# Weight-split granularity raised from two blocks to four, with the raw, split-weight and scratch pools resized and the retention job's pacing adjusted

A Trainium2 kernel in Tile, reviewed for correctness before it was run.

## The reference

~~~python
import math
import jax
import jax.numpy as jnp
from jax import lax
import numpy as np
D_MODEL = 1024
BATCH = 1
SEQ = 512
DEPTH = 2
DEC_BATCH = 1
DEC_SEQ = 32
PAST_LEN = 256
CHUNK = 64
N_LEFT_CHUNKS = 8
N_BAND = N_LEFT_CHUNKS + 1
BAND_ROWS = N_LEFT_CHUNKS * CHUNK
HEAD_DIM = 64
N_HEADS_A = 8
W_A = N_HEADS_A * HEAD_DIM
REL_CLIP = 128
N_HEADS_B = 8
W_B = N_HEADS_B * HEAD_DIM
W_C = 512
N_BLOCKS_C = 8
BLOCK_C = W_C // N_BLOCKS_C
CONV_W = 4
LRU_C = 8.0
PLE_DIM = 256
N_BRANCH = 3
ROPE_BASE = 10000.0
ALPHA = (2 * DEPTH) ** 0.25
BETA = (8 * DEPTH) ** -0.25
LN_EPS = 1e-5
NEG_INF = -1e30
SPLITS = [W_A] * 4 + [W_B] * 4 + [W_C] * 2 + [D_MODEL] * 3
N_IN = sum(SPLITS)
kernel_name = 'hybrid_chunk_stream_encoder_step'
def split_cols(u):
    out = []
    off = 0
    for w in SPLITS:
        out.append(u[..., off:off + w])
        off += w
    return out
def layer_norm(x, g, b):
    xf = x.astype(jnp.float32)
    mu = jnp.mean(xf, -1, keepdims=True)
    var = jnp.mean(jnp.square(xf - mu), -1, keepdims=True)
    y = (xf - mu) * lax.rsqrt(var + LN_EPS) * g.astype(jnp.float32) + b.astype(jnp.float32)
    return y.astype(x.dtype)
def group_norm_heads(y, g):
    b, t, h, d = y.shape
    yf = y.astype(jnp.float32)
    mu = jnp.mean(yf, -1, keepdims=True)
    var = jnp.mean(jnp.square(yf - mu), -1, keepdims=True)
    out = ((yf - mu) * lax.rsqrt(var + LN_EPS)).reshape(b, t, h * d) * g.astype(jnp.float32)
    return out.astype(y.dtype)
def rope(x, pos):
    half = HEAD_DIM // 2
    inv = ROPE_BASE ** (-jnp.arange(half, dtype=jnp.float32) / half)
    ang = pos.astype(jnp.float32)[:, None] * inv[None, :]
    c = jnp.cos(ang)[:, None, :]
    s = jnp.sin(ang)[:, None, :]
    xf = x.astype(jnp.float32)
    x1, x2 = xf[..., :half], xf[..., half:]
    return jnp.concatenate([x1 * c - x2 * s, x1 * s + x2 * c], -1).astype(x.dtype)
def rel_bias(table, qpos, kpos):
    idx = jnp.clip(qpos[:, None] - kpos[None, :], -REL_CLIP, REL_CLIP) + REL_CLIP
    return table.astype(jnp.float32)[:, idx]
def band_attention_prompt(q, k, v, table):
    b, s, h, d = q.shape
    nc = s // CHUNK
    qc = q.reshape(b, nc, CHUNK, h, d) * (d ** -0.5)
    pad = ((0, 0), (N_LEFT_CHUNKS, 0), (0, 0), (0, 0), (0, 0))
    kp = jnp.pad(k.reshape(b, nc, CHUNK, h, d), pad)
    vp = jnp.pad(v.reshape(b, nc, CHUNK, h, d), pad)
    scores = jnp.concatenate(
        [jnp.einsum('bcqhd,bckhd->bhcqk', qc, kp[:, o:o + nc]) for o in range(N_BAND)],
        axis=-1).astype(jnp.float32)
    qpos = N_LEFT_CHUNKS * CHUNK + jnp.arange(CHUNK)
    kpos = jnp.arange(N_BAND * CHUNK)
    scores = scores + rel_bias(table, qpos, kpos)[None, :, None]
    valid = (jnp.arange(nc)[:, None] + jnp.arange(N_BAND)[None, :]) >= N_LEFT_CHUNKS
    valid = jnp.repeat(valid, CHUNK, axis=1)
    scores = jnp.where(valid[None, None, :, None, :], scores, NEG_INF)
    probs = jax.nn.softmax(scores, axis=-1).astype(v.dtype)
    out = sum(jnp.einsum('bhcqk,bckhd->bcqhd', probs[..., o * CHUNK:(o + 1) * CHUNK], vp[:, o:o + nc])
              for o in range(N_BAND))
    return out.reshape(b, s, h, d)
def band_attention_sample(q, k, v, k_cache, v_cache, table):
    t = q.shape[1]
    c = k_cache.shape[1]
    d = q.shape[-1]
    keys = jnp.concatenate([k_cache.astype(k.dtype), k], axis=1)
    vals = jnp.concatenate([v_cache.astype(v.dtype), v], axis=1)
    qpos = PAST_LEN + jnp.arange(t)
    kpos = PAST_LEN - c + jnp.arange(c + t)
    scores = jnp.einsum('bqhd,bkhd->bhqk', q * (d ** -0.5), keys).astype(jnp.float32)
    scores = scores + rel_bias(table, qpos, kpos)[None]
    probs = jax.nn.softmax(scores, axis=-1).astype(v.dtype)
    return jnp.einsum('bhqk,bkhd->bqhd', probs, vals)
def retention(q, k, v, s0, blk):
    dt = q.dtype
    b, t, h, d = q.shape
    n = t // blk
    q = q.astype(jnp.float32).reshape(b, n, blk, h, d)
    k = k.astype(jnp.float32).reshape(b, n, blk, h, d)
    v = v.astype(jnp.float32).reshape(b, n, blk, h, d)
    log_g = jnp.log1p(-jnp.exp2(-5.0 - jnp.arange(h, dtype=jnp.float32)))
    i = jnp.arange(blk, dtype=jnp.float32)
    diff = i[:, None] - i[None, :]
    decay = jnp.where(diff >= 0, jnp.exp(log_g[:, None, None] * jnp.maximum(diff, 0.0)), 0.0)
    inner = jnp.einsum('bnihd,bnjhd->bnhij', q, k) * decay
    y_in = jnp.einsum('bnhij,bnjhe->bnihe', inner, v)
    zeta = jnp.exp(log_g[:, None] * (blk - 1.0 - i)[None, :])
    kv = jnp.einsum('bnjhd,bnjhe,hj->nbhde', k, v, zeta)
    g_blk = jnp.exp(log_g * blk)[None, :, None, None]
    def step(state, kv_n):
        return g_blk * state + kv_n, state
    s_final, s_prev = lax.scan(step, s0.astype(jnp.float32), kv)
    xi = jnp.exp(log_g[:, None] * (i + 1.0)[None, :])
    y_x = jnp.einsum('bnihd,nbhde,hi->bnihe', q, s_prev, xi)
    return (y_in + y_x).reshape(b, t, h, d).astype(dt), s_final.astype(s0.dtype)
def _lin_combine(e1, e2):
    a1, b1 = e1
    a2, b2 = e2
    return a1 * a2, a2 * b1 + b2
def rg_lru(xr, s_conv, s_lru, conv_w, conv_b, w_gate_a, b_gate_a, w_gate_x, b_gate_x, lru_lambda):
    b, t, w = xr.shape
    xpad = jnp.concatenate([s_conv.astype(xr.dtype), xr], axis=1)
    xc = conv_b + sum(xpad[:, j:j + t] * conv_w[j] for j in range(CONV_W))
    new_conv = xpad[:, t:].astype(s_conv.dtype)
    xb = xc.reshape(b, t, N_BLOCKS_C, BLOCK_C)
    r = jax.nn.sigmoid((jnp.einsum('btni,nij->btnj', xb, w_gate_a).reshape(b, t, w) + b_gate_a).astype(jnp.float32))
    ig = jax.nn.sigmoid((jnp.einsum('btni,nij->btnj', xb, w_gate_x).reshape(b, t, w) + b_gate_x).astype(jnp.float32))
    log_a = -LRU_C * r * jax.nn.softplus(-lru_lambda.astype(jnp.float32))
    a = jnp.exp(log_a)
    bx = jnp.sqrt(-jnp.expm1(2.0 * log_a)) * ig * xc.astype(jnp.float32)
    acc_a, acc_b = lax.associative_scan(_lin_combine, (a, bx), axis=1)
    h = acc_a * s_lru.astype(jnp.float32)[:, None, :] + acc_b
    return h.astype(xr.dtype), h[:, -1].astype(s_lru.dtype), new_conv
def layer(x, pe, pos, w_in, rel_table, gn_gain, conv_w, conv_b, w_gate_a, b_gate_a, w_gate_x, b_gate_x,
          lru_lambda, w_branch, w_out, ln_gain, ln_bias, w_ple, w_ple_gate,
          k_cache, v_cache, s_ret, s_conv, s_lru):
    b, t, _ = x.shape
    u = x @ w_in
    qa, ka, va, za, qb, kb, vb, zb, xr, zc, ga, gb, gc = split_cols(u)
    def heads(z):
        return z.reshape(b, t, -1, HEAD_DIM)
    qa, ka, va = heads(qa), heads(ka), heads(va)
    if k_cache is None:
        ya = band_attention_prompt(qa, ka, va, rel_table)
        rows = min(BAND_ROWS, t)
        new_k, new_v = ka[:, t - rows:], va[:, t - rows:]
        ret_blk = CHUNK
    else:
        ya = band_attention_sample(qa, ka, va, k_cache, v_cache, rel_table)
        new_k, new_v = ka, va
        ret_blk = t
    ya = ya.reshape(b, t, W_A) * jax.nn.silu(za)
    qb = rope(heads(qb), pos)
    kb = rope(heads(kb), pos) * (HEAD_DIM ** -0.5)
    yb, new_ret = retention(qb, kb, heads(vb), s_ret, ret_blk)
    yb = group_norm_heads(yb, gn_gain) * jax.nn.silu(zb)
    yc, new_lru, new_conv = rg_lru(xr, s_conv, s_lru, conv_w, conv_b, w_gate_a, b_gate_a,
                                   w_gate_x, b_gate_x, lru_lambda)
    yc = yc * jax.nn.silu(zc)
    merged = (jax.nn.sigmoid(ga) * (ya @ w_branch[0])
              + jax.nn.sigmoid(gb) * (yb @ w_branch[1])
              + jax.nn.sigmoid(gc) * (yc @ w_branch[2]))
    r = ALPHA * x + merged @ w_out
    r = r + jax.nn.sigmoid(r @ w_ple_gate) * (pe @ w_ple)
    return layer_norm(r, ln_gain, ln_bias), (new_k, new_v, new_ret, new_conv, new_lru)
def setup_inputs(seed: int = 0) -> dict:
    key = jax.random.key(seed)
    ks = iter(jax.random.split(key, 32))
    def nrm(shape, scale):
        return jax.random.normal(next(ks), shape, jnp.float32) * scale
    rows = min(BAND_ROWS, PAST_LEN)
    a0 = jax.random.uniform(next(ks), (DEPTH, W_C), jnp.float32, 0.9, 0.999)
    sig = a0 ** (1.0 / LRU_C)
    return {
        'x_prompt': nrm((BATCH, SEQ, D_MODEL), 1.0),
        'x_sample': nrm((DEC_BATCH, DEC_SEQ, D_MODEL), 1.0),
        'p_prompt': nrm((DEPTH, BATCH, SEQ, PLE_DIM), 1.0),
        'p_sample': nrm((DEPTH, DEC_BATCH, DEC_SEQ, PLE_DIM), 1.0),
        'cache_k_a': nrm((DEPTH, DEC_BATCH, rows, N_HEADS_A, HEAD_DIM), 1.0),
        'cache_v_a': nrm((DEPTH, DEC_BATCH, rows, N_HEADS_A, HEAD_DIM), 1.0),
        'state_ret': nrm((DEPTH, DEC_BATCH, N_HEADS_B, HEAD_DIM, HEAD_DIM), 0.5),
        'state_conv': nrm((DEPTH, DEC_BATCH, CONV_W - 1, W_C), 1.0),
        'state_lru': nrm((DEPTH, DEC_BATCH, W_C), 0.5),
        'w_in': nrm((DEPTH, D_MODEL, N_IN), D_MODEL ** -0.5),
        'rel_table': nrm((DEPTH, N_HEADS_A, 2 * REL_CLIP + 1), 0.5),
        'gn_gain': 1.0 + nrm((DEPTH, W_B), 0.1),
        'conv_w': nrm((DEPTH, CONV_W, W_C), CONV_W ** -0.5),
        'conv_b': nrm((DEPTH, W_C), 0.02),
        'w_gate_a': nrm((DEPTH, N_BLOCKS_C, BLOCK_C, BLOCK_C), BLOCK_C ** -0.5),
        'b_gate_a': nrm((DEPTH, W_C), 0.02),
        'w_gate_x': nrm((DEPTH, N_BLOCKS_C, BLOCK_C, BLOCK_C), BLOCK_C ** -0.5),
        'b_gate_x': nrm((DEPTH, W_C), 0.02),
        'lru_lambda': jnp.log(sig) - jnp.log1p(-sig),
        'w_branch': nrm((DEPTH, N_BRANCH, W_A, D_MODEL), (W_A ** -0.5) * BETA),
        'w_out': nrm((DEPTH, D_MODEL, D_MODEL), (D_MODEL ** -0.5) * BETA),
        'ln_gain': 1.0 + nrm((DEPTH, D_MODEL), 0.05),
        'ln_bias': nrm((DEPTH, D_MODEL), 0.02),
        'w_ple': nrm((DEPTH, PLE_DIM, D_MODEL), PLE_DIM ** -0.5),
        'w_ple_gate': nrm((DEPTH, D_MODEL, D_MODEL), D_MODEL ** -0.5),
    }
def reference(x_prompt, x_sample, p_prompt, p_sample, cache_k_a, cache_v_a, state_ret, state_conv,
              state_lru, w_in, rel_table, gn_gain, conv_w, conv_b, w_gate_a, b_gate_a, w_gate_x,
              b_gate_x, lru_lambda, w_branch, w_out, ln_gain, ln_bias, w_ple, w_ple_gate):
    bp, tp = x_prompt.shape[0], x_prompt.shape[1]
    ts = x_sample.shape[1]
    dt = x_prompt.dtype
    pos_p = jnp.arange(tp)
    pos_s = PAST_LEN + jnp.arange(ts)
    hp, hs = x_prompt, x_sample
    kp_l, vp_l, rp_l, cp_l, lp_l = [], [], [], [], []
    ks_l, vs_l, rs_l, cs_l, ls_l = [], [], [], [], []
    for l in range(DEPTH):
        wl = (w_in[l], rel_table[l], gn_gain[l], conv_w[l], conv_b[l], w_gate_a[l], b_gate_a[l],
              w_gate_x[l], b_gate_x[l], lru_lambda[l], w_branch[l], w_out[l], ln_gain[l], ln_bias[l],
              w_ple[l], w_ple_gate[l])
        hp, (k_p, v_p, r_p, c_p, s_p) = layer(
            hp, p_prompt[l], pos_p, *wl, None, None,
            jnp.zeros((bp, N_HEADS_B, HEAD_DIM, HEAD_DIM), dt),
            jnp.zeros((bp, CONV_W - 1, W_C), dt),
            jnp.zeros((bp, W_C), dt))
        hs, (k_s, v_s, r_s, c_s, s_s) = layer(
            hs, p_sample[l], pos_s, *wl, cache_k_a[l], cache_v_a[l],
            state_ret[l], state_conv[l], state_lru[l])
        kp_l.append(k_p); vp_l.append(v_p); rp_l.append(r_p); cp_l.append(c_p); lp_l.append(s_p)
        ks_l.append(k_s); vs_l.append(v_s); rs_l.append(r_s); cs_l.append(c_s); ls_l.append(s_s)
    return (hp, hs,
            jnp.stack(kp_l), jnp.stack(vp_l), jnp.stack(ks_l), jnp.stack(vs_l),
            jnp.stack(rp_l), jnp.stack(rs_l), jnp.stack(cp_l), jnp.stack(cs_l),
            jnp.stack(lp_l), jnp.stack(ls_l))
_drawn_inputs = setup_inputs
def setup_inputs(seed=0):
    import zlib
    import numpy as np
    out = dict(_drawn_inputs(seed))
    spreads = {}
    factors = {'cache_k_a': 8.0,
     'cache_v_a': 7.447,
     'rel_table': 8.0,
     'gn_gain': 7.822,
     'b_gate_a': 8.0,
     'b_gate_x': 7.785}
    for name, (base, spread) in spreads.items():
        noise = np.random.default_rng([zlib.crc32(name.encode()), seed]).standard_normal(out[name].shape)
        drawn = base * np.exp(spread * noise) if base else spread * noise
        out[name] = jnp.asarray(drawn.astype(out[name].dtype))
    for name, factor in factors.items():
        out[name] = (out[name] * factor).astype(out[name].dtype)
    return out
~~~

## The kernel before

This version passed the check below.

Parts that the change does not touch are left out, as marked.

~~~python
from contextlib import ExitStack
import numpy as np
import concourse.bass as bass
import concourse.tile as tile
from concourse import mybir
from concourse._compat import with_exitstack
F32 = mybir.dt.float32
F32R = mybir.dt.float32r
AF = mybir.ActivationFunctionType
ALU = mybir.AluOpType
MUL, ADD, SUB = ALU.mult, ALU.add, ALU.subtract
L = 2
D = 1024
NP, NS = 512, 32
N = NP + NS
H2 = N // 2
SPANS = ((0, 288), (288, N))
MM0 = 512 - SPANS[0][1]
TILES = ((0, 128), (128, 256), (256, 288), (288, 416), (416, N))
TILES_OF = ((0, 1, 2), (3, 4))
PAST = 256
HB = 64
ALPHA = float((2 * L) ** 0.25)
EPS = 1e-5
NEG = -1e30
BRANCH = {"A": 0, "B": 1, "C": 2}
COL0 = {"qa": 0, "ka": 512, "va": 1024, "za": 1536, "qb": 2048, "kb": 2560, "vb": 3072, "zb": 3584,
        "xr": 4096, "zc": 4608, "gA": 5120, "gB": 6144, "gC": 7168}
def layer_units():
    u = [[("pl", f)] for f in range(8)]
    u += [[("xr", 0), ("xr", 1)], [("wg", 0)], [("xr", 2)], [("xr", 3)]]
    u += [[("va", t)] for t in range(4)]
    for t in range(4):
# ... lines 34 to 39 left out
    u += [[(k, f)] for k in ("wo", "pg") for f in range(8)]
    return u
def blocks_of(kind):
    return 2 if kind == "pl" else 4 if kind[0] == "b" else 8
UNITS = layer_units()
BLOCKS = [(kind, t, k) for g in UNITS for k in range(blocks_of(g[0][0])) for kind, t in g]
NB = len(BLOCKS)
NCH = NB // 8
AT = {k: BLOCKS.index((k, 0, 0)) for k in ("xr", "wg", "pg")}
LEAD = 8
HELD = (6, 2)
WARM = 16
PACE = {
    "turn": 2, "tk": 1, "bc0": 3, "bc1": 4, "x": 5,
    "va0": 5, "va": 3, "step": 8, "attn_end": 9, "at1": 3, "at2": 2, "at3": 3, "sample": 11, "sa1": 4, "sa2": 4,
    "sa3": 3, "lt0": 2, "lt00": 8, "lt1": 8, "lt2": 5, "lt3": 3, "lru0": 3, "lru1": 3, "lru2": 1, "lru3": 3,
    "rope1": 6, "rope2": 5, "rope3": 3, "tok": 2, "kv": 4, "mu": 2, "mu2": 2, "dec": 2, "rs": 2, "y1": 3,
    "y2": 1, "y3": 1, "gn": 8, "gn1": 2, "gn2": 6, "gn3": 2}
VEC = {"va": 0, "tok": 0, "p0": 0, "p1": 0, "pt": 0, "kv": 0, "pv": 1, "yb": 0}
C_ID, C_O64, C_O1K, C_MK = 0, 128, 256, 384
C_COS, C_SIN = 512, 512 + N
C_XQ = C_SIN + N
C_XK = C_XQ + 4 * 128
C_G128, C_G32 = C_XK + 4 * 128, C_XK + 4 * 128 + 4
NC_ = C_G32 + 4
P_CW, P_CB, P_BA, P_BX, P_LAM, P_GN, P_LG, P_LB = 0, 16, 20, 24, 28, 32, 36, 44
P_SC, P_SL = 52, 64
P_S0 = 68
NPAR = P_S0 + 256
def constants():
    c = np.zeros((128, NC_), np.float32)
    c[:, C_ID:C_ID + 128] = np.eye(128)
    c[:64, C_O64:C_O64 + 64] = 1 / 64
    c[64:, C_O64 + 64:C_O64 + 128] = 1 / 64
    c[:, C_O1K:C_O1K + 128] = 1 / 1024
    inv = (np.float32(10000.0) ** (-np.arange(32, dtype=np.float32) / np.float32(32))).astype(np.float32)
    pos = np.concatenate([np.arange(NP), PAST + np.arange(NS)]).astype(np.float32)
    ang = (pos[None, :] * inv[:, None]).astype(np.float32).astype(np.float64)
    c[:, C_COS:C_COS + N] = np.tile(np.cos(ang), (4, 1))
    c[:, C_SIN:C_SIN + N] = np.concatenate([-np.sin(ang), np.sin(ang)] * 2)
    lg = np.log1p(-np.exp2(-5.0 - np.arange(8))).astype(np.float32).astype(np.float64)
    i = np.arange(128)
    c[:, C_MK:C_MK + 128] = i[None, :] >= i[:, None]
    for h in range(8):
        rows = slice(64 * (h % 2), 64 * (h % 2) + 64)
        p = h // 2
        c[rows, C_XQ + p * 128:C_XQ + (p + 1) * 128] = np.exp(lg[h] * (i + 1.0))[None]
        c[rows, C_XK + p * 128:C_XK + (p + 1) * 128] = np.exp(-lg[h] * (i + 1.0))[None]
        c[rows, C_G128 + p] = np.exp(lg[h] * 128.0)
        c[rows, C_G32 + p] = np.exp(lg[h] * 32.0)
    return c
def bc(ap, dims):
    return bass.AP(ap.tensor, ap.offset, [ap.ap[0], *dims])
@with_exitstack
def encoder(ctx: ExitStack, tc, xT, pT, W, RB, KC, VC, PAR, CST, LGB, o_y, o_k, o_v, o_rp, o_rs, o_cv, o_lr):
    nc = tc.nc
    V, S, G, T, Q = nc.vector, nc.scalar, nc.gpsimd, nc.tensor, nc.sync
    pool = lambda name, bufs, **k: ctx.enter_context(tc.tile_pool(name=name, bufs=bufs, **k))
    cp = pool("cp", 1)
    slab = pool("slab", 15)
    wr = pool("wr", 4)
    wp = pool("wp", LEAD // 2 + 3)
    tp_ = pool("tmp", 13)
    sm = pool("sm", 6)
    qs = pool("qs", 1)
    PS = bass.MemoryType.PSUM
    ps_mm = pool("ps_mm", 2, space=PS)
    ps_sc = pool("ps_sc", 2, space=PS)
    ps_tp = pool("ps_tp", 1, space=PS)
    ps_pv = pool("ps_pv", 1, space=PS)
    def sl(name, dt=F32, shape=(128, 4, N)):
        return slab.tile(list(shape), dt, tag="slab", name=name)
    def tmp(name, shape=(128, N)):
        return tp_.tile(list(shape), F32, tag="tmp", name=name)
    def psum(kind):
        if kind == "mm":
            return ps_mm.tile([128, 1024], F32, tag="mm", name="mm")
        return {"sc": ps_sc, "tp": ps_tp, "pv": ps_pv}[kind].tile([128, 512], F32, tag=kind, name=kind)
    cst = cp.tile([128, NC_], F32, name="cst")
    par = [cp.tile([128, NPAR], F32, name=f"par{l}") for l in range(L)]
    eps = cp.tile([128, 1], F32, name="eps")
    sp = cp.tile([128, 2, L, 4], F32, name="sp")
    zero = cp.tile([128, H2], F32R, name="zero")
    mhalf = cp.tile([128, 3], F32, name="mhalf")
    bst = cp.tile([128, L, 5, 3, 6], F32, name="bst")
    lnst = cp.tile([128, L, 2, 15], F32, name="lnst")
    warm = cp.tile([128, 1], F32, name="warm")
    o64 = cp.tile([128, 128], F32R, name="o64")
    ident = cst[:, C_ID:C_ID + 128]
    jobs = []
    clock = [0]
    def add(job, delay=1):
        jobs.append([job, clock[0] + delay])
    def tick():
        clock[0] += 1
        stream()
        for j in list(jobs):
            while j[1] <= clock[0]:
                d = next(j[0], None)
                if d is None:
                    jobs.remove(j)
                    break
                j[1] = clock[0] + d
    def need(env, key):
        while key not in env:
            assert jobs, key
            tick()
    raw, parts, held = {}, {}, {}
    at = {"load": 0, "split": 0, "use": 0, "more": 0}
    def load(pieces=1, between=lambda: None):
        c = at["load"]
        while c in held:
            c += 1
        if c < L * NCH:
            t = wr.tile([128, 8, 128], F32, tag="raw", name="raw")
            raw[c] = t
            for k in range(0, 8, 8 // pieces):
                Q.dma_start(out=t[:, k:k + 8 // pieces, :], in_=W[c // NCH, c % NCH, :, k:k + 8 // pieces, :])
                if k == 0:
                    between()
            at["load"] = c + 1
    def split(n, h, lo):
        t = raw[n // 8][:, n % 8:n % 8 + 2]
        S.copy(h, t)
        V.tensor_tensor(lo, t, h.bitcast(F32), SUB)
        parts[n // 2] = (h, lo)
    def hold(n):
        held[n // 8] = sl("held", F32R, (128, 2, 8, 128))
        return [[held[n // 8][:, i, k:k + 2] for i in range(2)] for k in range(0, 8, 2)]
    def stream(lead=LEAD):
        while at["split"] < L * NB and at["split"] <= at["use"] + at["more"] + lead:
            n = at["split"]
            kind, f, k = BLOCKS[n % NB]
            if n // 2 not in parts:
                if kind == "wg" or kind == "pg" and f >= HELD[n // NB]:
                    if n % 8 == 0:
                        at["hold"] = hold(n)
                    h, lo = at["hold"][n % 8 // 2]
                else:
                    h = wp.tile([128, 2, 128], F32R, tag="wh", name="wh")
                    lo = wp.tile([128, 2, 128], F32R, tag="wl", name="wl")
                split(n, h, lo)
                if n % 8 == 6:
                    load()
            at["split"] += 2
    def split_ahead(l):
        for c in range((l + 1) * NCH, (l + 1) * NCH + (AT["xr"] + 16) // 8):
            t = wr.tile([128, 8, 128], F32, tag="raw", name="raw")
            raw[c] = t
            Q.dma_start(out=t, in_=W[c // NCH, c % NCH])
            views = hold(8 * c)
            yield 8
            for i, v in enumerate(views):
                split(8 * c + 2 * i, *v)
                yield 3
    def block(ps, xh, xl, first, last, hfs=(0, 1), n=None):
        if n is None:
            n = at["use"]
            at["use"] += 1
        h, lo = parts[n // 2]
        for i, (w, x) in enumerate(((h, xh), (h, xl), (lo, xh))):
            for hf in hfs:
                a, b = SPANS[hf]
                T.matmul(ps[:, MM0 + a:MM0 + b], lhsT=w[:, n % 2, :], rhs=x[:, a:b],
                         start=first and i == 0, stop=last and i == 2)
    def copy(what, c=0):
        v = VEC[what]
        return V.tensor_copy if v == 1 or v == 2 and c % 2 else S.copy
    def hilo(h, lo, src):
        S.copy(h, src)
        V.tensor_tensor(lo, src, h.bitcast(F32), SUB)
    def busy(n):
        ps = psum("mm")
        for _ in range(n):
            T.matmul(ps[:, :H2], lhsT=zero[:, :128], rhs=zero, start=True, stop=True)
    st = {"xh": [sl("xh", F32R) for _ in range(2)], "xl": [sl("xl", F32R) for _ in range(2)]}
    x0 = [sl("x0") for _ in range(2)]
    ple_in = {}
    def ple_load(l):
        pr = sl("pr")
        ple_in[l] = (pr, sl("phl", F32R))
        for k in range(2):
            Q.dma_start(out=pr[:, k], in_=pT[l, :, k])
    def ple_split(l):
        pr, p2 = ple_in[l]
        for k in range(2):
            hilo(p2[:, k], p2[:, 2 + k], pr[:, k])
    V.memset(zero.bitcast(F32), 0.0)
    busy(WARM)
    V.memset(eps, EPS)
    V.memset(mhalf, -0.5)
    V.memset(lnst, 0.0)
    S.copy(warm, eps)
    load(2, lambda: ple_load(0))
    for k in range(0, 8, 2):
        if k < 6:
            load()
        Q.dma_start(out=x0[k // 4][:, k % 4:k % 4 + 2], in_=xT[:, k:k + 2])
    for l in range(L):
        Q.dma_start(out=par[l], in_=PAR[l])
    def decay_rates():
        t = tmp("rates", (128, 5, L, 4))
        lam, ng, e, z, acc = (t[:, i] for i in range(5))
        for l in range(L):
            V.tensor_copy(lam[:, l], par[l][:, P_LAM:P_LAM + 4])
        stt = V.scalar_tensor_tensor
        steps = [(V.tensor_scalar, ng, lam, -1.0, None, MUL), (V.tensor_tensor, z, lam, ng, ALU.max),
                 (S.activation, e, z, AF.Exp, 0.0, -1.0), (V.tensor_scalar, z, e, 2.0, None, ADD),
                 (V.reciprocal, z, z), (V.tensor_tensor, e, e, z, MUL), (V.tensor_tensor, z, e, e, MUL),
                 (V.tensor_scalar, acc, z, 1.0 / 17, None, MUL)]
        steps += [(stt, acc, acc, 1.0 / q, z, ADD, MUL) for q in (15, 13, 11, 9, 7, 5, 3)]
        steps += [(V.tensor_scalar, acc, acc, 1.0, 2.0, ADD, MUL), (V.tensor_tensor, acc, acc, e, MUL),
                  (stt, acc, ng, 0.0, acc, ALU.max, ADD), (V.tensor_scalar, sp[:, 0], acc, 4.0, None, MUL),
                  (V.tensor_scalar, sp[:, 1], acc, -8.0, None, MUL)]
        for f, *args in steps:
            yield 1
            f(*args)
    def layer(l, env, nxt):
        pa = par[l]
        def pcol(c, t):
            return pa[:, c + t:c + t + 1]
        def flip(dst, src, c0, rows, eng):
            tp = psum("tp")
            for t in range(4):
                T.transpose(tp[:rows, t * 128:(t + 1) * 128], src[:, t, c0:c0 + rows], ident)
            eng(dst, tp[:rows])
        def tok_steps(src, tok, toks, d):
            for c in range(5):
                flip(tok[:, c] if c < 4 else toks, src, c * 128, 128 if c < 4 else NS, copy("va" if src is env["VA"] else "tok", c))
                yield d
        def bias_loads(p):
            for j in range(2):
                b = tmp("bias", (128, 512))
                Q.dma_start(out=b, in_=RB[l, 2 * p + j])
                env["bias", p, j] = b
        def va_job():
            tok, toks = sl("vatok", shape=(128, 4, 512)), tmp("vatoks", (NS, 512))
            yield from tok_steps(env["VA"], tok, toks, PACE["va"])
            env["vatok"], env["vatoks"] = tok, toks
        def exps(x, sc, b):
            s = sm.tile([128, 4], F32, tag="sst", name="sst")
            V.tensor_tensor_reduce(out=x, in0=sc, in1=b, scale=-1.0, scalar=3e38, op0=ADD, op1=ALU.min,
                                   accum_out=s[:, 0:1])
            S.activation(x, x, AF.Exp, bias=s[:, 0:1], scale=-1.0, accum_out=s[:, 1:2])
            return x, s
        def norm(x, s):
            V.reciprocal(s[:, 2:3], s[:, 1:2])
            V.tensor_scalar(x, x, s[:, 2:3], None, MUL)
        def attn_job():
            while not all(k in env for k in ("vatok", "gates", ("K", 0))):
                yield 2
            env["ya"] = sl("ya")
# ... lines 292 to 294 left out
            for p in range(4):
                while ("K", p) not in env:
                    yield 2
                for j in range(2):
                    G.memset(env["bias", p, j][0:64, 448:512], NEG)
                for qs in ((0, 1), (2,), (3,)):
                    if qs[0] == 2 and p < 3:
                        bias_loads(p + 1)
                    add(attn_step(p, qs))
                    yield PACE["step"]
            yield PACE["attn_end"]
            flush()
# ... lines 307 to 310 left out
        def attn_step(p, qs):
# ... lines 312 to 316 left out
            for j in range(2):
                xs.append(tmp("sx", (128, 512)))
            for i in qs:
                n = (i + 1) * 128
# ... lines 321 to 336 left out
            for j in range(2):
                tp = psum("tp")
                for c in range(0, o, 128):
                    T.transpose(tp[:, c:c + 128], xs[j][:, c:c + 128], ident)
                copy("p%d" % j)(xs[j][:, :o], tp[:, :o])
                yield PACE["at3"]
            env["pvs"].append(lambda: attn_pv(p, qs, xs))
        def attn_pv(p, qs, xs):
# ... lines 345 to 356 left out
            if qs[-1] == 3:
                copy("pv")(env["ya"][:, p, :NP], pv)
        def sample_loads():
            t = sl("kvc", shape=(128, 4 * N))
# ... lines 361 to 364 left out
            V.tensor_copy(ks[:, :, PAST:], env["kn"])
            return ks, vc
        def sample_job():
            ks, vc = sample_loads()
            sb = [tmp("sb", (128, PAST + NS)) for _ in range(2)]
            for h in range(8):
                Q.dma_start(out=sb[h % 2][32 * (h // 2):32 * (h // 2) + 32],
                            in_=RB[l, h, 0:NS, 128:128 + PAST + NS])
            while "ya" not in env:
                yield 2
            yield PACE["sample"]
            xs = []
            for j in range(2):
                r = slice(64 * j, 64 * j + 64)
                sc = psum("sc")
                for p in range(4):
                    T.matmul(sc[32 * p:32 * p + 32, :PAST + NS], lhsT=env["qs"][r, p], rhs=ks[r, p],
                             tile_position=(64 * j, 32 * p))
                xs.append(exps(tmp("sx", (128, PAST + NS)), sc[:, :PAST + NS], sb[j]))
                yield PACE["sa1"]
            for x in xs:
# ... lines 386 to 388 left out
            for j in range(2):
                x = xs[j][0]
                tp = psum("tp")
                for kt in range(3):
                    rows = 128 if kt < 2 else NS
                    T.transpose(tp[:rows, kt * 128:(kt + 1) * 128], x[:, kt * 128:kt * 128 + rows], ident)
                x = tmp("PT", (128, 384))
                copy("pt")(x[:, :256], tp[:, :256])
                copy("pt")(x[:NS, 256:], tp[:NS, 256:384])
                pts.append(x)
                yield PACE["sa3"]
            pv = psum("sc")
            for p in range(4):
                for kt in range(3):
                    rows = 128 if kt < 2 else NS
                    for j in range(2):
                        h = 2 * p + j
                        hs = slice(h * 64, h * 64 + 64)
                        T.matmul(pv[64 * j:64 * j + 64, p * 32:p * 32 + 32],
                                 lhsT=vc[:, kt, hs] if kt < 2 else env["vatoks"][:, hs],
                                 rhs=pts[j][:rows, kt * 128 + p * 32:kt * 128 + p * 32 + 32],
                                 start=kt == 0, stop=kt == 2, tile_position=(0, 64 * j))
            V.tensor_copy(env["ya"][:, :, NP:], pv[:, :128].rearrange("p (a b) -> p a b", a=4))
            env["ya2"] = True
        W547 = NP + 3 + NS
        def lru_tile(t):
            if t == 0:
                env["lru"] = [sl("lru_r"), sl("lru_i"), sl("lru_a")]
            R, I, _ = env["lru"]
            xrp = env["xrp"]
            xc = tmp("xc", (128, W547))
            S.activation(xc, xrp[:, t, 0:W547], AF.Identity, scale=pcol(P_CW, t), bias=pcol(P_CB, t))
            for j in range(1, 4):
                V.scalar_tensor_tensor(xc, xrp[:, t, j:j + W547], pcol(P_CW + 4 * j, t), xc, MUL, ADD)
            yield PACE["lt1"]
            xch, xcl = (tp_.tile([128, W547], F32R, tag="tmp", name="xch") for _ in range(2))
            hilo(xch, xcl, xc)
            yield PACE["lt2"]
            for g in range(2):
                w, lo = ([parts[(l * NB + AT["wg"] + g * 4 + t) // 2][i][:, t % 2] for i in range(2)])
                ps = psum("sc"), psum("pv")
                for i, (wg, x) in enumerate(((w, xch), (w, xcl), (lo, xch))):
                    for p_, c0 in ((ps[0], 0), (ps[1], W547 - 274)):
                        T.matmul(p_[:, :274], lhsT=wg, rhs=x[:, c0:c0 + 274], start=i == 0, stop=i == 2)
                d = (I if g else R)[:, t]
                b_ = pcol(P_BX if g else P_BA, t)
                S.activation(d[:, :274], ps[0][:, :274], AF.Sigmoid, bias=b_)
                S.activation(d[:, 274:NP], ps[1][:, 1:NP - 273], AF.Sigmoid, bias=b_)
                S.activation(d[:, NP:], ps[1][:, 274 - NS:274], AF.Sigmoid, bias=b_)
                yield PACE["lt3"]
            G.tensor_tensor(I[:, t, :NP], I[:, t, :NP], xc[:, :NP], MUL)
            G.tensor_tensor(I[:, t, NP:], I[:, t, NP:], xc[:, NP + 3:], MUL)
            if t == 3:
                env["gates"] = True
                add(lru_job())
        def lru_job():
            R, I, A = env["lru"]
            for t in range(4):
                S.activation(A[:, t], R[:, t], AF.Exp, scale=sp[:, 1, l, t:t + 1])
                S.activation(R[:, t], R[:, t], AF.Tanh, scale=sp[:, 0, l, t:t + 1])
                yield PACE["lru0"]
            y = I
            for t in range(4):
                r, a = R[:, t], A[:, t]
                V.scalar_tensor_tensor(r, a, 1.0, r, ADD, MUL)
                V.tensor_scalar(a, r, -1.0, 1.0, MUL, ADD)
                V.scalar_tensor_tensor(r, a, 1.0, r, ADD, MUL)
                yield PACE["lru1"]
            for t in range(4):
                S.activation(R[:, t], R[:, t], AF.Sqrt)
                yield PACE["lru2"]
            for t in range(4):
# ... lines 461 to 468 left out
        def rope_tile(key, t, x):
            a = env[key][:, t]
            sw = tmp("swap")
            for b in range(0, 128, 64):
                Q.dma_start(out=sw[b:b + 32], in_=a[b + 32:b + 64])
# ... lines 474 to 485 left out
        def ret_job():
            e3 = lambda ap: ap.rearrange("p (h e) -> p h e", e=64)
            while ("KB", 3) not in env or "ya1" not in env or "ya2" not in env:
                yield 2
            KB = env["KB"]
            vt, vts = sl("vbtok", shape=(128, 4, 512)), tmp("vbtoks", (NS, 512))
            yield from tok_steps(env["VB"], vt, vts, PACE["tok"])
            kt, kts = sl("kbtok", shape=(128, 4, 512)), tmp("kbtoks", (NS, 512))
            yield from tok_steps(KB, kt, kts, PACE["tok"])
            kv = sl("kv", shape=(128, 16, 64))
            std = sl("states", shape=(128, 16, 128))
            G.memset(std, 0.0)
            kvs = tmp("kvs", (128, 4, 64))
            for cs in ((0, 1), (2, 3), (4,)):
                ps = psum("sc")
# ... lines 501 to 507 left out
                m = 4 * len(cs)
                copy("kv")(kv[:, 4 * cs[0]:4 * cs[0] + m] if c < 4 else kvs,
                           ps[:, :64 * m].rearrange("p (a b) -> p a b", a=m))
                yield PACE["kv"] * len(cs)
            mu = sm.tile([128, 64], F32, tag="mu", name="mu", bufs=1)
# ... lines 513 to 519 left out
            for c in range(4):
                e = vh[:, 8 * c:8 * c + 8]
                G.tensor_tensor(e, e, bc(mu[:, 8 * c:8 * c + 8], [[1, 8], [0, 64]]), SUB)
                yield PACE["mu2"]
            G.tensor_tensor(e3(vts), e3(vts), bc(mu[:NS, 32:40], [[1, 8], [0, 64]]), SUB)
            yield 2
            g128 = bc(cst[:, C_G128:C_G128 + 4], [[1, 4], [0, 64]])
# ... lines 527 to 538 left out
            smu = mu[:, 40:56]
            V.tensor_reduce(smu[:, :12], kv[:, :12], mybir.AxisListType.X, ADD)
            V.tensor_reduce(smu[:, 12:], s0, mybir.AxisListType.X, ADD)
            V.tensor_scalar(smu, smu, 1.0 / 64, None, MUL)
            yield 3
            for j in range(2):
                r = slice(64 * j, 64 * j + 64)
                V.tensor_tensor(std[r, :12, 64 * j:64 * j + 64], kv[r, :12], bc(smu[r, :12], [[1, 12], [0, 64]]), SUB)
                V.tensor_tensor(std[r, 12:, 64 * j:64 * j + 64], s0[r], bc(smu[r, 12:], [[1, 4], [0, 64]]), SUB)
            yield 6
            while ("QB", 3) not in env or "ya1" not in env:
                yield 2
            QB = env["QB"]
            mask = cst[:, C_MK:C_MK + 128]
            ins = tmp("ins", (NS, 2, 4, 32))
            for j in range(2):
                r = slice(64 * j, 64 * j + 64)
                sc = psum("sc")
                for p in range(4):
                    T.matmul(sc[:NS, p * 32:p * 32 + 32], lhsT=KB[r, p, NP:], rhs=QB[r, p, NP:],
                             tile_position=(64 * j, 0))
                V.tensor_tensor(ins[:, j], sc[:NS, :128].rearrange("p (a b) -> p a b", a=4),
                                bc(mask[:NS, :NS], [[0, 4], [1, 32]]), MUL)
            yield 2
            def scores(p):
                scs = [psum("sc") for _ in range(2)]
                for c in range(4):
                    cc = slice(c * 128, c * 128 + 128)
                    for j in range(2):
                        r = slice(64 * j, 64 * j + 64)
                        T.matmul(scs[j][:, cc], lhsT=KB[r, p, cc], rhs=QB[r, p, cc])
                return scs
            scs = scores(0)
            for p in range(4):
                inn = []
                for sc in scs:
                    x = tmp("inner", (128, 512))
                    V.tensor_tensor(x.rearrange("p (c i) -> p c i", c=4), sc.rearrange("p (c i) -> p c i", c=4),
                                    bc(mask, [[0, 4], [1, 128]]), MUL)
                    inn.append(x)
                    yield PACE["y1"]
                yield PACE["y2"]
                pv = psum("pv")
                for c in range(1, 4):
                    cc = slice(c * 128, c * 128 + 128)
                    T.matmul(pv[:, cc], lhsT=std[:, (c - 1) * 4 + p], rhs=QB[:, p, cc], start=c == 1, stop=False)
                for c in range(4):
                    cc = slice(c * 128, c * 128 + 128)
                    for j in range(2):
                        h = 2 * p + j
                        T.matmul(pv[64 * j:64 * j + 64, cc], lhsT=vt[:, c, h * 64:h * 64 + 64], rhs=inn[j][:, cc],
                                 start=False, stop=c == 3)
                if p < 3:
                    scs = scores(p + 1)
                copy("yb")(QB[:, p, :NP], pv)
                yield PACE["y3"]
            pv = psum("pv")
            for q in range(4):
                for j in range(2):
                    h = 2 * q + j
                    T.matmul(pv[64 * j:64 * j + 64, q * 32:q * 32 + 32], lhsT=vts[:, h * 64:h * 64 + 64],
                             rhs=ins[:, j, q], start=q == 0, stop=False, tile_position=(0, 64 * j))
            for q in range(4):
                T.matmul(pv[:, q * 32:q * 32 + 32], lhsT=std[:, 12 + q], rhs=QB[:, q, NP:], start=False, stop=q == 3)
            S.copy(QB[:, :, NP:], pv[:, :128].rearrange("p (a b) -> p a b", a=4))
            yield 2
            env["yb_"] = QB
            for t in range(4):
                add(group_norm(t), 1 + PACE["gn"] * t)
        def group_norm(t):
            y = env["yb_"][:, t]
            sq = tmp("sq")
            S.activation(sq, y, AF.Square)
            yield PACE["gn1"]
            h, lo = (tp_.tile([128, N], F32R, tag="tmp", name="sqh") for _ in range(2))
            hilo(h, lo, sq)
            yield PACE["gn2"]
            ps = psum("sc"), psum("sc")
            for hf in range(2):
                for i, x in enumerate((h, lo)):
                    T.matmul(ps[hf][:, :H2], lhsT=o64, rhs=x[:, hf * H2:(hf + 1) * H2], start=i == 0, stop=i == 1)
            for hf in range(2):
# ... lines 621 to 630 left out
        def span(hf):
            return slice(0, N) if hf is None else slice(*SPANS[hf])
        last = l == L - 1
        def rt(f, hf):
            return env["r", f // 4][:, f % 4, span(hf)]
        bs = bst[:, l]
        def turn(ps, c, f0, f1):
# ... lines 638 to 643 left out
        def stats_job(hf, q):
            for c in range(5) if hf is None else TILES_OF[hf]:
# ... lines 646 to 649 left out
                if last:
                    env["tk", c, q] = tmp("tk", (128, 512))
                    S.copy(env["tk", c, q][:n], ps[:n])
                yield PACE["tk"]
            if q:
# ... lines 655 to 665 left out
        def ln_job(hf):
# ... lines 667 to 676 left out
            if last:
                yield from tok_ln(hf, tiles, mv, A, B)
                return
            V.scalar_tensor_tensor(B, mv[:, :, 0], -1.0, A, MUL, MUL)
            yield PACE[f"bc{hf}"]
            AB = []
# ... lines 683 to 690 left out
            A = tmp("lnA")[:, span(hf)]
            V.tensor_copy(A, AB[1])
            yield 1
            while hf and ("x", 7, 0) not in nxt:
                yield 1
            for f in range(2, 8):
                G.tensor_tensor(rt(f, hf), rt(f, hf), A, MUL)
            for f in range(9):
                if f < 8:
                    r, y = rt(f, hf), tmp("lnY")[:, span(hf)]
                    S.activation(y, AB[0], AF.Identity, scale=pcol(P_LG, f), bias=pcol(P_LB, f))
                    if f < 2:
                        V.tensor_tensor(r, r, A, MUL)
                    V.scalar_tensor_tensor(r, r, pcol(P_LG, f), y, MUL, ADD)
                if f:
                    e = f - 1
                    h, lo = (st[k][e // 4][:, e % 4, span(hf)] for k in ("xh", "xl"))
                    hilo(h, lo, rt(e, hf))
                    nxt["x", e, hf] = True
                yield 1 + f % 2
        def tok_ln(hf, tiles, mv, A, B):
# ... lines 712 to 714 left out
            for q, i, c in work:
                n = TILES[c][1] - TILES[c][0]
                x = env["tk", c, q][:n]
                y = xs[q, i] = tmp("ty", (128, 512))[:n] if hf and q else x
                V.scalar_tensor_tensor(y, x, mv[:n, i, 0:1], gain[:n, q], SUB, MUL)
                if not hf:
                    yield 1
            for q, i, c in work:
# ... lines 723 to 726 left out
                Q.dma_start(out=o_y[a:b, 512 * q:512 * q + 512], in_=y)
                if not hf:
                    yield 1
        KEY = {"ka": "KT", "va": "VA", "qb": "QB", "kb": "KB", "vb": "VB"}
        def evac(kind, t, ps, hf=None):
            pv = ps[:, MM0:MM0 + N]
            if kind in KEY:
                key = KEY[kind]
# ... lines 735 to 739 left out
                else:
                    S.copy(d, pv)
                if kind == "ka":
                    if t == 0:
# ... lines 744 to 759 left out
            elif kind == "qa":
                if t == 0:
                    env["QTh"], env["QTl"] = sl("QTh", F32R), sl("QTl", F32R)
                    env["qs"], env["kn"] = (qs.tile([128, 4, NS], F32, name=k) for k in ("qs", "kn"))
                h = env["QTh"][:, t]
                S.mul(h, pv, 0.125)
                V.scalar_tensor_tensor(env["QTl"][:, t], pv, 0.125, h.bitcast(F32), MUL, SUB)
                S.mul(env["qs"][:, t], pv[:, NP:], 0.125)
            elif kind == "xr":
# ... lines 769 to 772 left out
                xrp = env["xrp"]
                S.copy(xrp[:, t, 3:3 + NP], pv[:, :NP])
                S.copy(xrp[:, t, NP + 6:], pv[:, NP:])
                if t == 3:
                    Q.dma_start(out=o_cv[l, :, :, 0:3], in_=xrp[:, :, NP:NP + 3])
                    Q.dma_start(out=o_cv[l, :, :, 3:6], in_=xrp[:, :, NP + NS + 3:NP + NS + 6])
                add(lru_tile(t), PACE["lt00"] if t == 1 else PACE["lt0"])
            elif kind in ("za", "zb", "zc"):
# ... lines 781 to 783 left out
                if t == 0:
                    env[kind] = (sl(kind + "h", F32R), sl(kind + "l", F32R))
                h, lo = env[kind]
                z = tmp("z")
                S.activation(z, pv, AF.Sigmoid)
                if kind == "zb":
# ... lines 790 to 792 left out
                V.tensor_tensor(z, z, y[:, t], MUL)
                hilo(h[:, t], lo[:, t], z)
            elif kind[0] == "g":
                sg = tmp("sg")
                S.activation(sg, pv, AF.Sigmoid)
                env["sg", t] = sg
# ... lines 799 to 813 left out
            elif kind == "pl":
                if t % 4 == 0:
                    env["ple", t // 4] = sl("ple")
                S.copy(env["ple", t // 4][:, t % 4], pv)
            elif kind == "wo":
                a, b = t // 4, t % 4
# ... lines 820 to 831 left out
        def gate(t, ps, hf):
            r = rt(t, hf)
            sg = tmp("sg")[:, span(hf)]
            S.activation(sg, ps[:, MM0:MM0 + N][:, span(hf)], AF.Sigmoid)
            yield 1
            V.tensor_tensor(sg, sg, env["ple", t // 4][:, t % 4, span(hf)], MUL)
            V.tensor_tensor(r, r, sg, ADD)
            if t == 3 or t == 7 and not (last and hf):
                yield PACE["turn"]
                add(stats_job(hf, t // 4), 0)
            elif t in (6, 7) and last and hf:
                add(stats_end(t), 2 * (t == 6))
        def by_halves(units, together):
            first, m = at["use"], len(units)
            pss = [psum("mm") for _ in units] if together else [None] * m
            order = [(u, k) for k in range(8) for u in range(m)] if together else \
                    [(u, k) for u in range(m) for k in range(8)]
            for hf in range(2):
                for i, (u, k) in enumerate(order):
                    need(env, ("x", k, hf))
                    if i % 2 == 0:
                        at["more"] += 0.5 * together
                        tick()
                    if not together and k == 0:
                        pss[u] = psum("mm")
                    block(pss[u], st["xh"][k // 4][:, k % 4], st["xl"][k // 4][:, k % 4], k == 0, k == 7, (hf,),
                          first + i if hf else None)
                    if not together and k == 7:
                        evac(*units[u], pss[u], hf)
            if together:
# ... lines 862 to 864 left out
        for group in UNITS:
            kind, t = group[0]
            if kind == "wg":
                at["use"] += 8
                at["more"] = 0
                continue
            if l + 1 < L and kind == "wo" and t == 3:
# ... lines 872 to 888 left out
            for k in range(nk):
                for ps in pss:
# ... lines 891 to 897 left out
                    else:
                        need(env, ("x", k, 1))
                        if len(group) > 1:
                            at["more"] += 0.5
                        xh, xl = st["xh"][a][:, b], st["xl"][a][:, b]
                    tick()
# ... lines 904 to 906 left out
    def x_job(env):
# ... lines 908 to 914 left out
        yield from decay_rates()
        S.copy(o64, cst[:, C_O64:C_O64 + 128])
    with tc.manual_schedule():
        envs = [{} for _ in range(L + 1)]
# ... lines 919 to 925 left out
def kernel(**inputs):
# ... lines 927 to 930 left out
    def feat(a, t):
        a = np.moveaxis(a, -1, 0)
        return np.moveaxis(a.reshape(t, 128, *a.shape[1:]), 0, 1)
    xT = feat(np.concatenate([g["x_prompt"][0], g["x_sample"][0]]), 8)
    pT = np.stack([feat(np.concatenate([g["p_prompt"][l, 0], g["p_sample"][l, 0]]), 2) for l in range(L)])
    W = np.empty((L, NCH, 128, 8, 128), f32)
    for l in range(L):
        for n, (kind, t, k) in enumerate(BLOCKS):
            if kind == "wg":
                W[l, n // 8, :, n % 8] = 0
                for b in range(2):
# ... lines 942 to 952 left out
    RB = np.ascontiguousarray(g["rel_table"][:, :, idx])
    KC = np.stack([feat(g["cache_k_a"][l, 0].reshape(PAST, 512), 4) for l in range(L)])
    VC = np.stack([g["cache_v_a"][l, 0].reshape(2, 128, 512).transpose(1, 0, 2) for l in range(L)])
    PAR = np.empty((L, 128, NPAR), f32)
# ... lines 957 to 972 left out
    for k in ins:
        ins[k] = np.ascontiguousarray(ins[k])
        args.append(nc.dram_tensor(f"in_{k}", ins[k].shape, F32, kind="ExternalInput").ap())
    for k, shape in outs.items():
        args.append(nc.dram_tensor(k, shape, F32, kind="ExternalOutput").ap())
    with tile.TileContext(nc) as tc:
        encoder(tc, *args)
    r = run_bass_kernel_spmd(nc, [{f"in_{k}": v for k, v in ins.items()}], core_ids=[0]).results[0]
    def tok(a):
        return a.transpose(2, 1, 0).reshape(a.shape[2], -1)
    def both(a, n):
        return [np.stack([tok(a[l][:, :, s]).reshape(1, -1, *n) for l in range(L)])
                for s in (slice(0, a.shape[3] * NP // N), slice(a.shape[3] * NP // N, None))]
    y = r["o_y"]
# ... lines 987 to 990 left out
    lr = [np.stack([tok(r["o_lr"][l][:, :, s:s + 1]) for l in range(L)]) for s in (0, 1)]
    return (y[None, :NP], y[None, NP:], kp, vp, ks, vs, ret[0], ret[1], cv[0], cv[1], lr[0], lr[1])
~~~

## The change

Weight blocks are split into a float32r high part and a residual four at a time instead of two, which halves the number of ScalarE copies and VectorE subtractions and so their fixed per-instruction cost. The first chunk keeps two-block steps so the first matmuls can start early. The SBUF freed by one fewer raw chunk buffer pays for larger split tiles and one more scratch tile. The retention job waits four more ticks before its first score matmuls, to keep them off the critical path.

~~~diff
--- before.py
+++ after.py
@@ -96,11 +96,11 @@
     V, S, G, T, Q = nc.vector, nc.scalar, nc.gpsimd, nc.tensor, nc.sync
     pool = lambda name, bufs, **k: ctx.enter_context(tc.tile_pool(name=name, bufs=bufs, **k))
     cp = pool("cp", 1)
     slab = pool("slab", 15)
-    wr = pool("wr", 4)
-    wp = pool("wp", LEAD // 2 + 3)
-    tp_ = pool("tmp", 13)
+    wr = pool("wr", 3)
+    wp = pool("wp", LEAD // 4 + 2)
+    tp_ = pool("tmp", 14)
     sm = pool("sm", 6)
     qs = pool("qs", 1)
     PS = bass.MemoryType.PSUM
     ps_mm = pool("ps_mm", 2, space=PS)
@@ -157,51 +157,52 @@
                 Q.dma_start(out=t[:, k:k + 8 // pieces, :], in_=W[c // NCH, c % NCH, :, k:k + 8 // pieces, :])
                 if k == 0:
                     between()
             at["load"] = c + 1
-    def split(n, h, lo):
-        t = raw[n // 8][:, n % 8:n % 8 + 2]
-        S.copy(h, t)
-        V.tensor_tensor(lo, t, h.bitcast(F32), SUB)
-        parts[n // 2] = (h, lo)
+    def split(n, h, lo, step=4):
+        for k in range(0, 4, step):
+            t = raw[n // 8][:, n % 8 + k:n % 8 + k + step]
+            S.copy(h[:, k:k + step], t)
+            V.tensor_tensor(lo[:, k:k + step], t, h[:, k:k + step].bitcast(F32), SUB)
+        parts[n // 4] = (h, lo)
     def hold(n):
         held[n // 8] = sl("held", F32R, (128, 2, 8, 128))
-        return [[held[n // 8][:, i, k:k + 2] for i in range(2)] for k in range(0, 8, 2)]
+        return [[held[n // 8][:, i, k:k + 4] for i in range(2)] for k in range(0, 8, 4)]
     def stream(lead=LEAD):
         while at["split"] < L * NB and at["split"] <= at["use"] + at["more"] + lead:
             n = at["split"]
             kind, f, k = BLOCKS[n % NB]
-            if n // 2 not in parts:
+            if n // 4 not in parts:
                 if kind == "wg" or kind == "pg" and f >= HELD[n // NB]:
                     if n % 8 == 0:
                         at["hold"] = hold(n)
-                    h, lo = at["hold"][n % 8 // 2]
+                    h, lo = at["hold"][n % 8 // 4]
                 else:
-                    h = wp.tile([128, 2, 128], F32R, tag="wh", name="wh")
-                    lo = wp.tile([128, 2, 128], F32R, tag="wl", name="wl")
-                split(n, h, lo)
-                if n % 8 == 6:
+                    h = wp.tile([128, 4, 128], F32R, tag="wh", name="wh")
+                    lo = wp.tile([128, 4, 128], F32R, tag="wl", name="wl")
+                split(n, h, lo, 2 if n < 8 else 4)
+                if n % 8 == 4:
                     load()
-            at["split"] += 2
+            at["split"] += 4
     def split_ahead(l):
         for c in range((l + 1) * NCH, (l + 1) * NCH + (AT["xr"] + 16) // 8):
             t = wr.tile([128, 8, 128], F32, tag="raw", name="raw")
             raw[c] = t
             Q.dma_start(out=t, in_=W[c // NCH, c % NCH])
             views = hold(8 * c)
             yield 8
             for i, v in enumerate(views):
-                split(8 * c + 2 * i, *v)
-                yield 3
+                split(8 * c + 4 * i, *v)
+                yield 6
     def block(ps, xh, xl, first, last, hfs=(0, 1), n=None):
         if n is None:
             n = at["use"]
             at["use"] += 1
-        h, lo = parts[n // 2]
+        h, lo = parts[n // 4]
         for i, (w, x) in enumerate(((h, xh), (h, xl), (lo, xh))):
             for hf in hfs:
                 a, b = SPANS[hf]
-                T.matmul(ps[:, MM0 + a:MM0 + b], lhsT=w[:, n % 2, :], rhs=x[:, a:b],
+                T.matmul(ps[:, MM0 + a:MM0 + b], lhsT=w[:, n % 4, :], rhs=x[:, a:b],
                          start=first and i == 0, stop=last and i == 2)
     def copy(what, c=0):
         v = VEC[what]
         return V.tensor_copy if v == 1 or v == 2 and c % 2 else S.copy
@@ -231,9 +232,9 @@
     V.memset(lnst, 0.0)
     S.copy(warm, eps)
     load(2, lambda: ple_load(0))
     for k in range(0, 8, 2):
-        if k < 6:
+        if k < 4:
             load()
         Q.dma_start(out=x0[k // 4][:, k % 4:k % 4 + 2], in_=xT[:, k:k + 2])
     for l in range(L):
         Q.dma_start(out=par[l], in_=PAR[l])
@@ -424,9 +425,9 @@
             xch, xcl = (tp_.tile([128, W547], F32R, tag="tmp", name="xch") for _ in range(2))
             hilo(xch, xcl, xc)
             yield PACE["lt2"]
             for g in range(2):
-                w, lo = ([parts[(l * NB + AT["wg"] + g * 4 + t) // 2][i][:, t % 2] for i in range(2)])
+                w, lo = ([parts[(l * NB + AT["wg"] + g * 4 + t) // 4][i][:, t] for i in range(2)])
                 ps = psum("sc"), psum("pv")
                 for i, (wg, x) in enumerate(((w, xch), (w, xcl), (lo, xch))):
                     for p_, c0 in ((ps[0], 0), (ps[1], W547 - 274)):
                         T.matmul(p_[:, :274], lhsT=wg, rhs=x[:, c0:c0 + 274], start=i == 0, stop=i == 2)
@@ -567,8 +568,9 @@
                     for j in range(2):
                         r = slice(64 * j, 64 * j + 64)
                         T.matmul(scs[j][:, cc], lhsT=KB[r, p, cc], rhs=QB[r, p, cc])
                 return scs
+            yield 4
             scs = scores(0)
             for p in range(4):
                 inn = []
                 for sc in scs:
~~~

## The check

The check is the build for the chip, then a run in the instruction-level simulator with its race detector on. The run must end, and the outputs must be finite and agree with the reference within bounds. The ways it can end:

A. it passes
B. a data race: two accesses to the same memory (SBUF, PSUM or DRAM) that nothing orders, a PSUM bank conflict among them
C. a semaphore race: a wait that different increments can meet, or an increment or clear that is not ordered with a wait and can change what the wait sees
D. deadlock or hang: instructions wait on each other for ever, whether the build finds the cycle, the simulator stops, or the run times out
E. NaN or inf turns up in an output or on the way
F. wrong values: finite, but they differ from the reference by more than the check allows
G. a read of memory that was never written or still holds another tile's data, or an access out of bounds
H. the build refuses the kernel: no space, an operand or instruction that the hardware rules do not allow, or a check of the builder such as low-precision accumulation
I. the chip stops the program with an error

## The review, before the run

**Indices.** `parts` is now keyed by `n // 4`, and every reader changed with it.
- `block` uses `parts[n // 4]` with `w[:, n % 4, :]`.
- `lru_tile` uses `(l * NB + AT["wg"] + g * 4 + t) // 4` with `[:, t]`.
- The unit list gives 16 `pl` and 16 `xr` blocks before `wg`, so `AT["wg"]` is 32. Summing the kinds gives NB = 760. Both are multiples of 4, so `t` is the offset inside the group.
- `hold` returns two views of four blocks, and both users index them that way (`n % 8 // 4`, `8 * c + 4 * i`).
- `wg` and each `pg` unit start on multiples of 8, so no group of four mixes held and pooled blocks.

**Split body.** `step` 2 or 4 covers the four blocks exactly. `h[:, k:k + step].bitcast(F32)` is a slice followed by a bitcast, as the held views already were. The arithmetic is unchanged, and both halves are still written as F32R by a compute instruction.

**Split tiles, 4 per tag.** `stream` splits while `n <= use + more + 8`.
- With `more` = 0, at use ≡ 0 (mod 4) the live tiles start at use, use+4 and use+8. At use ≡ 3 they start at use-3, use+1 and use+5. That is three of four.
- While `more` grows in layer 0, use = 19 gives a limit of 19 + 2 + 8 = 29. Tiles 16, 20, 24 and 28 are then live, which is exactly four.
- Later `wg` blocks go to a slab, and the count falls back to three.
- In `by_halves`, use + more + 8 reaches base + 48, so tiles 40, 44 and 48 are live.
- Any older tile's last matmul precedes the request in program order, so no cycle forms.

**Raw chunks, 3 buffers.** The prologue now loads chunks 0, 1 and 2. Each later `load()` follows the second half-split (`n % 8 == 4`), so the stream alone never exceeds three.

**`split_ahead`, the least trusted place.** It asks for a `wr` tile while all three are taken. Its DMA waits on the Sync queue for the oldest chunk's last split, and its own first copy comes 8 ticks later.
- `tick` runs `stream()` before jobs. With one block per tick, any 8 ticks contain exactly one crossing of use ≡ 4 (mod 8), so the release comes first.
- If it starts at `wo` 3 (use 656), request ticks are 1, 21, 41 and 61. Releases are 5, 29, 45 and 69, and first reads are 9, 29, 49 and 69.
- The second and fourth have no spare tick, but the stream's split still precedes the job's copy within that tick.
- An idle `need` tick inside these windows would deadlock ScalarE. The visible `need` calls concern `x`, which the `wo` and `pg` stages already have.
- Delayed loads also land in time: chunk 86 gets its slot at tick 13 and is read at 25; chunk 89 gets its slot at 35 and is read at 49.
- The last split is at tick 75 (use about 730), before the half-wise `pg` 6 at 744. The stream also finds chunks 95 to 98 already in `parts`.

**The extra `yield 4`.** No `sc` tile is pending there, because both `ins` products are emitted before it. Attention and sampling are finished (`ya1`, `ya2`). It keeps `vt`, `std`, `KB` and `QB` alive four ticks longer against 15 slabs. A slab request falling in that gap could block ScalarE, but consumers of the normalised result come after it. Hidden lines leave some doubt.

**Space.** Per partition: `wr` −4096, split tiles +2048, scratch +2188 (2208 padded), a net of about +160 bytes. Counting 15 slabs at 8800 (assuming the padded `xr` tile sets the size), 14 scratch tiles, the raw chunks, the split tiles, the constants and the small tiles gives roughly 209,000. The Trainium skill's SBUF page gives about 208 KiB usable, or 212,992. It should fit. PSUM is unchanged at 8 banks.

**Safe.** There is no manual semaphore; Tile orders partial writes of `h` and `lo` against the matmuls. Every weight byte that is read is written. No numerics change.

A 0.79, B 0.01, C 0.01, D 0.11, E 0.01, F 0.02, G 0.01, H 0.04, I 0.00.

Forecast: A

## The result

The version passed the check. It also gave the right result on a Trainium2 chip.

## An earlier try

An earlier version of this change deadlocked:

~~~text
DeadlockException: Deadlock detected!
Tile raw_1196 (needed by I-1197, InstDMACopy from kernel.py::157) is waiting for a slot of tag 'raw' (without tag= or offset=, a tile's tag is its name) of pool 'wr' (bufs=3); all of that tag's slots are held by raw_1018, raw_1113, raw_952.
If the tiles on a line above must be live at the same time, raise bufs= for their tag or give some of them another tag.
  line 980, in kernel: with tile.TileContext(nc) as tc:
~~~

From that version to this one:

~~~diff
--- before.py
+++ after.py
@@ -227,19 +227,19 @@
             hilo(p2[:, k], p2[:, 2 + k], pr[:, k])
     V.memset(zero.bitcast(F32), 0.0)
     busy(WARM)
     V.memset(eps, EPS)
     V.memset(mhalf, -0.5)
     V.memset(lnst, 0.0)
     S.copy(warm, eps)
     load(2, lambda: ple_load(0))
     for k in range(0, 8, 2):
-        if k < 6:
+        if k < 4:
             load()
         Q.dma_start(out=x0[k // 4][:, k % 4:k % 4 + 2], in_=xT[:, k:k + 2])
     for l in range(L):
         Q.dma_start(out=par[l], in_=PAR[l])
     def decay_rates():
         t = tmp("rates", (128, 5, L, 4))
         lam, ng, e, z, acc = (t[:, i] for i in range(5))
         for l in range(L):
             V.tensor_copy(lam[:, l], par[l][:, P_LAM:P_LAM + 4])
@@ -563,19 +563,19 @@
             yield 2
             def scores(p):
                 scs = [psum("sc") for _ in range(2)]
                 for c in range(4):
                     cc = slice(c * 128, c * 128 + 128)
                     for j in range(2):
                         r = slice(64 * j, 64 * j + 64)
                         T.matmul(scs[j][:, cc], lhsT=KB[r, p, cc], rhs=QB[r, p, cc])
                 return scs
-            yield PACE["y3"]
+            yield 4
             scs = scores(0)
             for p in range(4):
                 inn = []
                 for sc in scs:
                     x = tmp("inner", (128, 512))
                     V.tensor_tensor(x.rearrange("p (c i) -> p c i", c=4), sc.rearrange("p (c i) -> p c i", c=4),
                                     bc(mask, [[0, 4], [1, 128]]), MUL)
                     inn.append(x)
                     yield PACE["y1"]
~~~

## Which parts matter

Each of these was run through the same check:

- the change without its part at lines 100 to 102 (from `wr = pool("wr", 4)`) of the kernel before: was refused by the build ("ValueError: Not enough space for pool "tmp" with 28.03125 kb per partition, max_allocated=0 in MemoryType.SB. There was 19.40625 kb per partition left /   Pool allocated at kernel.py:97 /   line 981, in kernel: encoder(tc, *args)")
- the change without its part at lines 177 to 194 (from `h, lo = at["hold"][n % 8 // 2]`) of the kernel before: was refused by the build ("IndexError: slice (Some(0), Some(4), None) for dimension 1 is out of range [0, 2] for [128, 2, 128] /   line 981, in kernel: encoder(tc, *args) /   line 921, in encoder: stream(2)")

## Why

**Raw chunks: three slots, and the prologue decides.** In the printed code only the splits read a raw chunk, and `stream()` and `split_ahead` emit them after the prologue. The code calls `load(2, lambda: ple_load(0))` and then `load()` inside `if k < 4:`, for k = 0 and 2. That makes three chunks for the three slots of `pool("wr", 3)`.

The earlier try kept `if k < 6:`, which makes four loads, and it deadlocked over `raw` with `bufs=3`. Its line 157 is the DMA in `load()`. In code order the three held tiles are loaded first, then comes the waiter, and the splits that would free a slot come after it. The numbers 952, 1018, 1113 and 1196 lie 66 to 95 apart, while the prologue's loads stand only a few instructions apart, so the waiter is most likely a later `load()` from `stream()`: with four chunks loaded ahead, that call asks for a slot after one chunk's splits and before the next chunk's, while three unsplit chunks hold every slot. The message names only the slots, so the remaining edge that closes the cycle is not shown. The same step also changed a yield, but the message points at `wr`.

**Later loads.** `if n % 8 == 4: load()` follows the chunk's second split, so with three chunks loaded ahead, and apart from the ticks in which `split_ahead` holds a slot, a slot's last readers stand before the request in code order. Leaving `== 6` there would never fire, since n now moves in fours, and `raw[n // 8]` would lack chunk 3 (not run).

**Split tiles.** `wp.tile([128, 4, 128], ...)` must match `h[:, k:k + step]`. The run without that part was refused with an IndexError: a slice of 4 on `[128, 2, 128]`. The pool has LEAD // 4 + 2 = 4 buffers per tag. The tightest visible point is use = 19 with `more` = 2: the limit is 29, and tiles 16, 20, 24 and 28 are live. With three buffers, tile 28's first write would wait for block 19's matmuls, which stand later in code. Whether that would hang or only stall was not run.

**Space.** The run without the pool lines needed 28.03125 kb for 13 scratch tiles, which is 28,704 bytes, or 2,208 each. It had 19.40625 kb, or 19,872 bytes, left. The new sizes give back 4,096 from `wr` and 12,288 from `wp`, so 36,256 bytes are free. Fourteen scratch tiles take 30,912 and leave 5,344 for `sm` and `qs`. Their visible tiles need about 1,472 bytes. A fourth raw buffer, or a fifth buffer in `wp`, costs 4,096 and would leave only 1,248 (not run).

**Indices.** `parts[n // 4]` with `w[:, n % 4, :]`, and `[:, t]` in `lru_tile`, agree because `AT["wg"]` is 32 and NB is a multiple of 4. A leftover `t % 2` would pick the wrong gate weights for t = 2 and 3 and give finite wrong values (not run).

**Not settled.** `split_ahead` asks for a fourth raw slot while the stream holds three. The pass shows that this works in this order, but the lines that start it are left out, so its margin is not measured. Whether `yield 4` is needed is also open: the earlier try had `yield PACE["y3"]`, one tick, and failed over `raw`. No run isolates the fourteenth scratch tile.

## On a chip

This version also gave the right result on a Trainium2 chip, so for those inputs the run settles what the simulator pass left open. The Trainium skill's ScalarE page describes activations as table-driven cubics that are not fp32-exact, but this change does not touch them. No timing is shown, so whether the larger splits save time is open.

## The review in hindsight

The forecast was right. The step that decided it was the count "The prologue now loads chunks 0, 1 and 2" against three raw buffers, followed by the check that each later `load()` comes after the chunk's second split. The earlier try, which kept a fourth prologue load, deadlocked on that pool.

The space estimate also held. The refused run gives 2,208 bytes per scratch tile, the padded size the review used, and its net of about +160 bytes comes out exactly: −4,096 + 2,048 + 2,208. The four-tile peak at use = 19 is consistent with the pass.

One flaw is real but harmless. The tick table for `split_ahead` rests on "If it starts at `wo` 3 (use 656)", and the lines that start that job are left out. The review marked the start with an "if" and called the place the least trusted, but it then listed exact request, release and read ticks. The pass shows that the order works. It does not confirm those numbers.

## What to carry to other kernels

When a pool loses a buffer, count at each request the tiles whose last reader stands later in code, the prologue's loads included: four chunks loaded ahead against three slots deadlocked here, and three passed. When a tile grows, resize its pool in the same edit and redo the byte sum, since the larger tiles with the old pool sizes were refused for space. When a group size changes, follow it through tile shapes, slices, dictionary keys, modulo tests and loop steps; the run that kept the old tile shape was refused with an index error.
